# A change to a kernel

A Trainium2 kernel in raw Bass. Each change is traced through the code before it is run; then its result is given, and at the end why.

## The inputs

From the reference program:

~~~python
D_MODEL = 2048
BATCH = 1
SEQ = 256
DEPTH = 1
POOL_WIDTH = 1024
POOL_GROUPS = 4
POOL_WINDOWS = (2, 4, 8, 16)
POOL_GROUP_DIM = POOL_WIDTH // POOL_GROUPS
CONF_WIDTH = 1024
CONF_KERNEL = 31
SCONV_WIDTH = 1024
SCONV_KERNEL = 3
N_BRANCH = 3
OFF_POOL = POOL_WIDTH
OFF_CONF = OFF_POOL + 2 * CONF_WIDTH
OFF_SCONV = OFF_CONF + 3 * SCONV_WIDTH
D_IN = OFF_SCONV + N_BRANCH * D_MODEL
D_FF = 5504
FFN_KERNEL = 3
EPS = 1e-6
DEPTH_2 = 2
GRID_W = 64
CTX_LEN = 256
HD = 64
H_A = 8
D_A = H_A * HD
H_B = 12
HKV_B = 4
D_B = H_B * HD
KV_B = HKV_B * HD
H_C = 6
NOPE_C = 128
ROPE_DIM = 64
QK_C = NOPE_C + ROPE_DIM
V_C = 128
D_C = H_C * V_C
Q_LORA = 768
KV_LORA = 512
D_MIX = D_A + D_B + D_C
N_IN = 3 * D_A + D_B + 2 * KV_B + Q_LORA + KV_LORA + ROPE_DIM + D_MIX
NA_ROWS = 8
NA_COLS = 16
SW_WINDOW = 128
SW_BLOCK = 128
Q_BLOCK = 128
ROPE_BASE = 10000.0
ADA_SCALE = 0.5
NEG_INF = -1e30
_drawn_inputs = setup_inputs
def setup_inputs(seed=0):
    out = dict(first_inputs(seed))
    for name, value in second_inputs(seed + 1).items():
        if name != "x":
            out[name + "_2"] = value
    return out
def setup_inputs(seed=0):
    import zlib
    import numpy as np
    out = dict(_drawn_inputs(seed))
    spreads = {}
    factors = {'gate_b': 8.0,
     'pool_scale': 2.673,
     'conf_conv_b': 4.894,
     'conf_ln_g': 3.374,
     'conf_ln_b': 8.0,
     'ctx_2': 3.242,
     'norm_w_2': 8.0,
     'b_ada_2': 8.0,
     'qn_a_2': 8.0,
     'kn_a_2': 8.0,
     'rpb_a_2': 8.0,
     'qn_b_2': 8.0,
     'kn_b_2': 8.0,
     'sink_b_2': 8.0,
     'qa_norm_2': 8.0,
     'kva_norm_2': 8.0,
     'w_qb_2': 4.386,
     'qn_c_2': 8.0,
     'kn_c_2': 8.0}
    for name, (base, spread) in spreads.items():
        noise = np.random.default_rng([zlib.crc32(name.encode()), seed]).standard_normal(out[name].shape)
        drawn = base * np.exp(spread * noise) if base else spread * noise
        out[name] = __import__('jax').numpy.asarray(drawn.astype(out[name].dtype))
    for name, factor in factors.items():
        out[name] = (out[name] * factor).astype(out[name].dtype)
    return out
~~~

## The kernel

This version passes the check below. Parts that the changes do not touch are left out, as marked.

~~~python
from contextlib import ExitStack
import numpy as np
import concourse.bass as bass
from concourse import mybir
F32 = mybir.dt.float32
F32R = mybir.dt.float32r
ALU = mybir.AluOpType
ACT = mybir.ActivationFunctionType
AX_X = mybir.AxisListType.X
P = 128
D = 2048
S = 256
KD = D // P
EPS = 1e-6
SLOTS = 8
HI_SLOTS = 4
QW = 8 * P
BANKS = 4
# ... lines 19 to 34 left out
FF_GROUPS = FF_CH // FF_GROUP
FF_REST = FF_CH - FF_GROUPS * FF_GROUP
FF_K = 3
LAYERS = 2
HD = 64
H_A, H_B, HKV_B, H_C = 8, 12, 4, 6
QK_C = 192
# ... lines 42 to 54 left out
def weave(quarters, mods, before=0, lags=(0, 1, 2)):
# ... lines 56 to 76 left out
FFN_WEAVE = [weave([2] * 2 * FF_GROUP + [1] * KD, m, lags=(0, 3, 4)) for m in MOD_GROUPS]
REST_WEAVE = weave([2] * 2 * FF_REST + [1] * KD, [0] * (2 * FF_REST + KD))
Z_SPLIT = [(2, 6, 8), (4, 5, 7)]
# ... lines 80 to 84 left out
ROW_WEAVE = {name: weave([2] * len(m), m) for name, m in ROW_MODS.items()}
# ... lines 86 to 91 left out
Z_WEAVE = [weave([2] * Z_SPLIT[0][0], [0] * KD), weave([2] * Z_SPLIT[1][0], [0] * KD, Z_BEFORE)]
OUT_WEAVE = weave([2] * KD, MOD_OUT)
Z_MODS = [0, Z_BEFORE]
FFN_BLOCK = [sum(map(sum, MOD_GROUPS[:g])) // 8 for g in range(FF_GROUPS)]
FFN_AT = [3 * KD * g + 8 * FFN_BLOCK[g] for g in range(FF_GROUPS)]
# ... lines 97 to 119 left out
Q0, T0 = {}, {}
# ... lines 121 to 126 left out
    banks, free, last = [], [], {}
# ... lines 128 to 137 left out
BANK, FREE = _banks()
# ... lines 139 to 143 left out
def _converted():
    of = []
    for name, nq, _ in PHASES:
        own = set()
        if name == "ffn":
            own = {FFN_AT[g] + pos for g in range(FF_GROUPS) for e in FFN_WEAVE[g] for pos, _ in e["mods"]}
        elif name in ("z0", "z1"):
            l = int(name[1])
            own = {pos for e in Z_WEAVE[l] for pos, _ in e["pre"] + e["mods"]}
        elif name in ROW_WEAVE or name in ("c1", "out0"):
            own = {pos for e in ROW_WEAVE.get(name, C1_WEAVE if name == "c1" else OUT_WEAVE) for pos, _ in e["mods"]}
# ... lines 155 to 200 left out
def build(nc, stream, xT, ctxT, params, consts, natten, out):
    c_dram = nc.dram_tensor("c_dram", (2, P * KD), F32, kind="Internal").ap()
    resid = nc.dram_tensor("resid_dram", (P, KD * 2 * S), F32, kind="Internal").ap()
    KIB = 1024
# ... lines 205 to 210 left out
    def sb(name, shape, dt, where, off=0):
# ... lines 212 to 228 left out
    X = sb("X", [KD, 2 * S], F32, "x")
# ... lines 230 to 233 left out
    qkv = sb("qkv", [12, 2 * S], F32, "q")
    vtok = sb("vtok", [4, 6 * P], F32, "q", 24 * KIB)
    ckvcat = sb("ckvcat", [KV_LORA // P, 4 * S], F32R, "q", 22 * KIB)
    cqk = sb("cqk", [18, 2 * S], F32, "hcat")
# ... lines 238 to 252 left out
    kpe_sum = sb("kpe_sum", [8], F32, "small", o)[:, 0:4]; o += 8 * 4
# ... lines 254 to 287 left out
    csq = sb("csq", [4, 2 * S], F32, "q", 12 * KIB)
# ... lines 289 to 295 left out
    with ExitStack() as ctx:
        psum = ctx.enter_context(nc.psum_tensor("psum", [P, 8, 512], F32))
        def sem(name):
            return ctx.enter_context(nc.semaphore(name))
        raw_in = [sem(f"raw_in{i}") for i in range(SLOTS)]
        hi_ready = sem("hi_ready")
        lo_ready = sem("lo_ready")
        weights_used = sem("weights_used")
        psum_free = sem("psum_free")
# ... lines 305 to 331 left out
        cat_lo = sem("cat_lo")
# ... lines 333 to 366 left out
        t_ready = sem("t_ready")
        pt_ready = sem("pt_ready")
        o_ready = sem("o_ready")
        o_used = sem("o_used")
# ... lines 371 to 376 stand in the diff
        rk_ready = sem("rk_ready")
        spread_ready = sem("spread_ready")
        spread_used = sem("spread_used")
        ycat_hi = sem("ycat_hi")
# ... lines 381 to 402 left out
        ones = cv("ones")
        halves = cv("halves")
        jobs = []
        src_no = cat_no = pair_no = 0
        def job(name, srcs, n, width, scale=(), cat=(), after=None, roped=False, eps=EPS, at_=None, pairs=None):
# ... lines 408 to 419 left out
        JOBS_OF = {}
        def group(name, fill):
# ... lines 422 to 437 left out
        def running(name, acc, c, dst, pairs=None, eps=EPS):
# ... lines 439 to 445 left out
        def chunks_w(l):
            return 2 * S if l == 0 else S
        QROPE, KN, KR = 6, 9, 15
        LORA_SUMS = {"ckv": (3,), "cq": (2, 3)}
        LORA_ADDS = {"ckv": (0, 3), "cq": (3, 4)}
        LORA_BASE = {"ckv": 6, "cq": 0}
        def layer_jobs(l):
# ... lines 453 to 455 left out
            def heads(base, count, pname, width, roped):
# ... lines 457 to 480 left out
        ropes, ROPES_OF = [], {}
# ... lines 482 to 492 left out
        def projections(name, l):
            w = chunks_w(l)
            tiles_, items = [], {}
            def at_(u, *item):
                items.setdefault(u, []).append(item)
# ... lines 498 to 516 left out
            else:
                for t in range(11):
                    tiles_.append((Q0[f"c{l}"] + (C1_WEAVE if l else ROW_WEAVE["c0"])[t]["pos"], 2, 8, hcat, 0, 2 * S if t < 5 else w, qkv, t + 6 if t < 5 else t - 5))
                for t in range(12):
                    tiles_.append((Q0[f"kvb{l}"] + t, 1, 4, ckvcat, 0, 2 * S, cqk if t < 6 else qkv, KN + t if t < 6 else t - 6))
                for t in range(9):
                    tiles_.append((Q0[f"qb{l}"] + t, 1, 6, hcat, 10, w, cqk, QROPE + t // 3 if t % 3 == 0 else 2 * (t // 3) + t % 3 - 1))
                k0, v0, q0_ = 11, 17, 23
                ckv, cq = JOBS_OF[f"ckv{l}"][0], JOBS_OF[f"cq{l}"][0]
                if l == 0:
                    for m in range(4):
                        at_(m + 1, "part", ckv, m, m)
                    at_(5, "sum", ckv, 0, 1)
                    for m in range(6):
                        at_(6 + m, "part", cq, m, 5 + m)
                    at_(k0, "sum", cq, 0, 1)
                    at_(k0 + 1, "sum", cq, 1, 2)
                else:
                    at_(4, "sq", ckv, 0, 4, 3)
                    at_(5, "sum", ckv, 0, 4)
                    at_(9, "sq", cq, 0, 3, 7)
                    at_(10, "sum", cq, 0, 3)
                    at_(k0, "sq", cq, 3, 6, 10)
                    at_(k0 + 1, "sum", cq, 3, 6)
                at_(5, "fin", ckv)
                for m in range(5):
                    at_(6 + m, "cat", ckv, m)
                at_(k0 + 1, "fin", cq)
                at_(k0 + 1, "kpe")
# ... lines 546 to 590 stand in the diff
        Y_EARLY = 6
        Y_PLACE = KD - Y_EARLY
        tiles_of_c = [projections("c", l)[0] for l in range(LAYERS)]
        def copied(first, t):
            return first + t + 1 + BANKS
        pairs, PAIRS_OF = [], {}
        biases = []
        def pair_of(l, kind, c, qt):
            q0 = P * qt
            ctx_q = qt >= 2
            k0, nk = (S, S) if ctx_q else (0, 2 * S)
            nt = 2 * S // nk
            u = dict(no=len(pairs), kind=kind, c=c, nk=nk, nt=nt, k0=k0, q0=q0, bias=None, swa=None, sink=None,
                     scale=(QK_C if kind == "c" else HD) ** -0.5)
            halves_ = [slice(HD * a, HD * a + HD) for a in range(2)]
            def queries(ap):
                return [ap[:, q0 + P * t:q0 + P * t + P] for t in range(nt)]
            if kind == "a":
                u.update(qk=[[(queries(qkv[r, c, :]), qkv[r, 4 + c, k0:k0 + nk]) for r in halves_]], v=[P * c, P * c + HD],
                         nv=HD, y=X[:, c, q0:q0 + P * nt])
                if not ctx_q:
                    u["bias"] = len(biases)
                    biases.append((l, c, qt))
            elif kind == "b":
# ... lines 615 to 663 left out
        def _(sp):
# ... lines 665 to 667 left out
            def first(n):
                sp.wait_ge(weights_used, n + 1)
# ... lines 670 to 686 left out
            def load(n0, i):
                for k in range(SLOTS):
                    n = n0 + SLOTS * i + k
                    sp.wait_ge(weights_used, n + 1)
                    src = stream[n] if isinstance(n, int) else \
                        stream[bass.ds(n, 1)].rearrange("a p c -> p (a c)")
                    sp.dma_start(raw[:, k, :], src).then_inc(raw_in[k], 16)
            n = SLOTS
            while n < NQ:
# ... lines 696 to 702 left out
                else:
                    sp.wait_ge(weights_used, n + 1)
                    w = used(n, 0)
                    sp.dma_start(raw[:, n % SLOTS, 0:w], stream[n][:, 0:w]).then_inc(raw_in[n % SLOTS], 16)
# ... lines 707 to 713 left out
        def _(act):
            def hi(c, d=0):
# ... lines 716 to 719 left out
                act.wait_ge(raw_in[slot], 16 * (s // SLOTS + 1) + 16 // SLOTS * d)
                act.wait_ge(weights_used, (SQ[c - HI_SLOTS] + SLOTS if c >= HI_SLOTS else HI_SLOTS + c) + d + 1)
# ... lines 722 to 728 left out
            def squares(j, a, b):
                J = jobs[j]
                if J["name"] in SPLIT:
                    n, i = J["src0"], 2 * (split_no(j) % 2)
                    act.wait_ge(sq_used, n - (j > 0 and jobs[j - 1]["name"] in SPLIT))
                    act.activation(sq[:, i, 0:J["width"]], J["srcs"][0][0], ACT.Square)
                    act.drain()
                    act.activation(sq_hi[:, i + 1, 0:J["width"]], sq[:, i, 0:J["width"]], ACT.Copy).then_inc(sq_split, 1)
                    return
                for m in range(a, b):
# ... lines 739 to 743 left out
                    act.activation(sq[p0:p1, n % 4, 0:J["width"]], ap, ACT.Square).then_inc(sq_ready, 1)
            def lora_square(j, m):
                J = jobs[j]
                a0, adds = LORA_ADDS[J["name"]]
                src = qkv[:, LORA_BASE[J["name"]] + m, 0:J["width"]]
                if m == 0:
                    act.activation(J["srcs"][0][0], src, ACT.Square).then_inc(part_ready, 1)
                elif m <= adds:
# ... lines 752 to 754 left out
                    act.activation(sq[:, a % 2, 0:J["width"]], src, ACT.Square).then_inc(part_ready, 1)
                else:
                    act.wait_ge(part_used, a0 + adds)
                    act.wait_ge(sq_used, J["src0"] + 1)
                    act.activation(J["srcs"][1][0], src, ACT.Square).then_inc(sq_ready, 1)
# ... lines 760 to 773 left out
            def run_job(j):
                J = jobs[j]
# ... lines 776 to 841 left out
            for k in range(16):
                hi(C0["pool"] + k + AHEAD)
                if k % 2 == 1:
# ... lines 845 to 850 left out
                    act.drain().then_inc(psum_free, 1)
                    if t:
                        piece(PIECE["pooled"] + t - 1, 0, thirdcat, t - 1, 0)
            def sconv(i):
                for k in range(24):
# ... lines 856 to 860 left out
                    bank = (T0["sconv"] + k // 2) % BANKS
                    if k % 6 == 1:
                        of_tile(ACT.Copy, sig, bank, s, d, SIG["sconv"] + c, 4 * i, c0=S)
                    elif k % 2 == 1:
                        n = 2 * (4 * i + c) + (k % 6 == 5)
                        act.wait_ge(weights_used, s + d + SLOTS + 1)
                        if n >= 2:
                            act.wait_ge(sconv_added, n - 1)
                        act.activation(tmp[:, n % 2, S:2 * S], psum[:, bank, S:2 * S], ACT.Copy).then_inc(sconv_right, 1)
# ... lines 870 to 873 left out
            for k in range(2):
                hi(C0["mix"] + k + AHEAD)
                act.wait_ge(weights_used, Q0["mix"] + k + SLOTS + 1)
# ... lines 877 to 880 left out
            def branch(name, r):
                def body(i):
                    for k in range(24):
# ... lines 884 to 889 left out
                        if k % 3 == 2:
# ... lines 891 to 893 left out
                            if name != "br_c":
                                act.wait_ge(weights_used, s + d + SLOTS + 1)
# ... lines 896 to 929 left out
            def y_hi(l, g):
# ... lines 931 to 935 left out
                act.activation(hcat[:, at:at + b - a, 0:chunks_w(l)], X[:, a:b, 0:chunks_w(l)], ACT.Copy).then_inc(ycat_hi, 1)
            def col_root(l, g):
                act.wait_ge(mean_sq_ready, 6 * l + g + 1)
# ... lines 939 to 952 left out
            def ffn(weave_, c0, cb, n, g=0, at_=None, wide=None):
                for t, e in enumerate(weave_):
                    if wide is not None and 0 < t <= 2 * n:
                        ts = T0["ffn"] + 32 * wide + t - 1
                        act.wait_ge(weights_used, SQ[c0 + weave_[t - 1]["cpos"] + 1] + SLOTS + 1)
                        act.wait_ge(psum_free, BANKS + ts - 1)
                        act.activation(tmp[:, (t - 1) % 2, S:2 * S], psum[:, BANK[ts], S:2 * S], ACT.Copy).then_inc(up_right, 1)
# ... lines 960 to 1007 left out
            def projected(name, l):
                tiles_, items = projections(name, l)
                first = T0[f"{name}{l}"]
                for u, (s, nq) in enumerate(t[0:2] for t in tiles_):
# ... lines 1012 to 1017 left out
                        hi(SQ.index(s) + 1 + AHEAD)
                return items[len(tiles_):]
            def for_heads(todo, first, l):
                for it in sorted(todo, key=lambda it: it[0] not in ("sq", "part", "csq")):
# ... lines 1022 to 1038 stand in the diff
                        n = it[1]
                        act.wait_ge(vt_ready, n + 1)
                        act.activation(vtok[:, :, vts[n][1]:vts[n][1] + P],
                                       psum[:, 7, :].rearrange("p (t c) -> p t c", t=4),
                                       ACT.Copy).then_inc(vt_used, 1)
                    elif it[0] == "cat" and it[2] < len(jobs[it[1]]["cat"]):
                        cat_hi_part(jobs[it[1]], it[2])
                    elif it[0] == "sq":
                        act.wait_ge(psum_free, copied(first, it[4]))
                        squares(it[1], it[2], it[3])
# ... lines 1049 to 1054 stand in the diff
                minus, total, sink = column("minus", no), column("total", no), column("sink", no)
                act.wait_ge(max_ready, no + 1)
                if no >= 2:
                    act.wait_ge(t_ready, no - 1)
# ... lines 1059 to 1075 left out
            def gate(l, z):
                name, t = Z_TILE[l][z]
                of_tile(ACT.Tanh, tmp, BANK[T0[name] + t], SQ[C0[name] + 2 * t + 1], 0, SIG[f"z{l}"] + z, 0,
                        width=chunks_w(l), scale=0.5)
# ... lines 1080 to 1148 left out
        def _(vec):
            def fence():
                vec.drain()
# ... lines 1152 to 1162 left out
            def tile_done(s, d):
                vec.wait_ge(weights_used, s + d + SLOTS + 1)
            def axpy(dst, src, scalar):
                return vec.scalar_tensor_tensor(dst, src, scalar, dst, ALU.mult, ALU.add)
            def cat_lo_part(J, m):
# ... lines 1168 to 1176 left out
                last.then_inc(cat_lo, 1)
            def deviation(j, between=None):
                J = jobs[j]
# ... lines 1180 to 1196 left out
            def cat_chunk(j, m):
                J = jobs[j]
                if m < len(J["cat"]):
                    ap, parts, cat, k = J["cat"][m]
                    n = J["cat0"] + m
                    if m >= 2:
                        vec.wait_ge(cat_lo, n - 1)
# ... lines 1204 to 1304 left out
            for k in range(16):
                lo(C0["pool"] + k + AHEAD)
                if k % 2 == 1:
# ... lines 1308 to 1313 left out
                    shift, m, src = 1, 0, u
                    while shift < POOL_WINDOWS[t // 2]:
# ... lines 1316 to 1318 left out
                        shift, src = 2 * shift, upad[:, m, :]
# ... lines 1320 to 1327 left out
            def sconv(i):
                for k in range(24):
# ... lines 1330 to 1336 left out
                    bank = (T0["sconv"] + k // 2) % BANKS
                    if k % 6 == 1:
                        no = SIG["sconv"] + c
                        vec.wait_ge(sig_ready, no + 4 * i + 1)
                        vec.tensor_tensor(half[:, 2, :], psum[:, bank, 0:S], sig[:, no % 2, :], ALU.add).then_inc(psum_free, 1)
                        vec.drain().then_inc(sig_used, 1)
                    elif k % 2 == 1:
                        n = 2 * (4 * i + c) + (k % 6 == 5)
                        vec.wait_ge(sconv_right, n + 1)
                        vec.tensor_tensor(half[:, 3 * (n % 2), :], psum[:, bank, 0:S], tmp[:, n % 2, S:2 * S],
                                          ALU.add).then_inc(psum_free, 1)
# ... lines 1348 to 1366 left out
            for k in range(2):
                lo(C0["mix"] + k + AHEAD)
                for m in range(4):
                    t = 4 * k + m
                    vec.wait_ge(mixed_hi, t + 1)
                    vec.scalar_tensor_tensor(hcat[:, KB + t, 3 * S:4 * S], psum[:, BANK[T0["mix"] + t], 0:S],
                                             pv("pool_scale", t), hcat[:, KB + t, S:2 * S].bitcast(F32), ALU.mult,
                                             ALU.subtract).then_inc(psum_free, 1)
            vec.drain().then_inc(mixed_lo, 1)
            def branch(name):
                def body(i):
                    for k in range(24):
                        s, d = Q0[name] + k, 24 * i
                        lo(C0[name] + k + AHEAD, d)
                        if k % 3 == 1:
                            t = k // 3
                            vec.wait_ge(right_ready, SIG[name] - SIG["br_c"] + t + 8 * i + 1)
                            vec.tensor_tensor(right[:, t % 2, :], psum[:, (T0[name] + 2 * t) % BANKS, 0:S],
                                              right[:, t % 2, :], ALU.add).then_inc(psum_free, 1)
                            vec.drain().then_inc(logit_ready, 1)
                        if k % 3 == 2:
                            t = k // 3
                            no = SIG[name] + t
                            acc = pick(X, 8 * i + t, S, 2 * S)
                            product = psum[:, (T0[name] + 2 * t + 1) % BANKS, 0:S]
                            dst = acc if name == "br_c" else half[:, t % 2, :]
                            if name == "br_c":
                                tile_done(s, d)
                                vec.wait_ge(sig_ready, no + 8 * i + 1)
                                vec.tensor_tensor(dst, product, sig[:, no % 2, :], ALU.mult).then_inc(psum_free, 1)
                            else:
                                vec.wait_ge(branch_right, SIG[name] - SIG["br_a"] + t + 8 * i + 1)
                                vec.tensor_tensor(dst, product, tmp[:, 0, S:2 * S], ALU.add).then_inc(psum_free, 1)
# ... lines 1400 to 1407 left out
                            else:
                                n = PIECE["acc"] + t
                                vec.wait_ge(piece_lo, n + 8 * i + 1)
                                vec.tensor_tensor(tmp[:, n % 2, 0:S], acc, dst, ALU.add).then_inc(piece_ready, 1)
# ... lines 1412 to 1453 left out
            def y_lo(l, g):
                a, b = YCAT[g]
                w, at = chunks_w(l), (a + Y_PLACE) % KD
                vec.wait_ge(ycat_hi, len(YCAT) * l + g + 1)
                vec.tensor_tensor(hcat[:, at:at + b - a, 2 * S:2 * S + w], X[:, a:b, 0:w],
                                  hcat[:, at:at + b - a, 0:w].bitcast(F32), ALU.subtract).then_inc(ycat_lo, 1)
            def mean_squares(l, g):
# ... lines 1461 to 1482 stand in the diff
                else:
                    vec.reciprocal(st, st)
                    fence()
                    for dst, f in ((q_factor, QK_C ** -0.5), (q_minus, -QK_C ** -0.5)):
                        vec.tensor_scalar(dst[:, 2 * (g - 3):2 * (g - 3) + 2, 0:nb], st, f, None, ALU.mult)
                    fence()
            def scale_k(l, g):
                vec.wait_ge(spread_ready, 3 * l + g + 1)
                for h in range(2):
                    k, a = cqk[:, KN + 2 * g + h, :], HD * h
                    vec.scalar_tensor_tensor(k, k, qk_weight, psum[:, 7 - h, :], ALU.mult, ALU.mult)
                    kr = cqk[a:a + HD, KR + g, :]
                    last = vec.tensor_tensor(kr, kr, psum[a:a + HD, 7 - h, :], ALU.mult)
                last.then_inc(spread_used, 1)
            stage("acc_cat")
            def add_both(bank, j):
                xj = pick(X, j, 0, S)
                vec.tensor_tensor(xj, psum[:, bank, 0:S], xj, ALU.add)
                fence()
                vec.tensor_tensor(xj, psum[:, bank, S:2 * S], xj, ALU.add).then_inc(psum_free, 1)
                vec.drain().then_inc(x_tile, 1)
            def add_up(bank, j):
                xj = pick(X, j, 0, S)
                vec.tensor_tensor(xj, psum[:, bank, 0:S], xj, ALU.add).then_inc(psum_free, 1)
# ... lines 1507 to 1509 left out
            def add_halves(bank, j):
# ... lines 1511 to 1513 left out
                vec.tensor_tensor(xj, psum[:, bank, S:2 * S], xj, ALU.add).then_inc(psum_free, 1)
# ... lines 1515 to 1554 left out
            def ffn(weave_, c0, q0, t0, cb, block0, n, g=0, at_=None, wide=None):
                for t, e in enumerate(weave_):
# ... lines 1557 to 1565 left out
                    if t < 2 * n:
# ... lines 1567 to 1569 left out
                        if wide is None:
                            vec.tensor_tensor(up[:, :], psum[:, (t0 + t) % BANKS, 0:S], rst_of(JOBS_OF["norm2"][0]),
                                              ALU.mult).then_inc(psum_free, 1)
                        else:
                            vec.wait_ge(up_right, 2 * FF_GROUP * (wide - 1) + t + 1)
                            vec.tensor_tensor(up[:, :], psum[:, (t0 + t) % BANKS, 0:S], tmp[:, t % 2, S:2 * S],
                                              ALU.add).then_inc(psum_free, 1)
# ... lines 1577 to 1623 left out
            def gate0_products(name, e, out):
                for pos, a in e["mods"]:
# ... lines 1626 to 1628 left out
                    vec.wait_ge(raw_in[s % SLOTS], 16 * (s // SLOTS + 1))
# ... lines 1630 to 1636 left out
            def gate1_products(e):
                for pos, a in e["mods"]:
# ... lines 1639 to 1641 left out
                    vec.wait_ge(raw_in[s % SLOTS], 16 * (s // SLOTS + 1))
# ... lines 1643 to 1648 left out
            def square_low(j):
                w, i = jobs[j]["width"], 2 * (split_no(j) % 2)
# ... lines 1651 to 1653 left out
            def projected(name, l):
                tiles_, items = projections(name, l)
                for u, (s, nq) in enumerate(t[0:2] for t in tiles_):
# ... lines 1657 to 1667 left out
                    for_heads(items[u], l)
                    if nq == 2:
                        lo(SQ.index(s) + 1 + AHEAD)
                    w, dst, j = tiles_[u][5:8]
# ... lines 1672 to 1678 stand in the diff
                    if name == "c" and u == 26:
                        vec.drain().then_inc(c_first, 1)
                return items[len(tiles_):]
            def for_heads(todo, l):
                lows = [it[1] for it in todo if it[0] == "sqlo"]
                fins = [it for it in todo if it[0] == "fin"]
                for it in todo:
                    if it[0] == "sqlo" and not fins:
                        square_low(it[1])
                    elif it[0] == "fin":
                        deviation(it[1], between=(lambda: square_low(lows[0])) if lows else None)
                    elif it[0] == "kpe":
                        vec.tensor_tensor(qk_weight, pv("kn_cn", l), pv("qn_cn", l), ALU.mult)
                        vec.tensor_scalar(cqk[:, KR, :], qkv[:, 10, :], pv("kn_cr", l), None, ALU.mult)
                    elif it[0] == "rope":
# ... lines 1694 to 1696 left out
                        if r in ROPES_OF[f"b{l}"]:
# ... lines 1698 to 1701 left out
                            continue
# ... lines 1703 to 1769 left out
            def z_done(l, z):
# ... lines 1771 to 1773 left out
                vec.scalar_tensor_tensor(X[:, z, 0:w], tmp[:, no % 2, 0:w], 1.0, psum[:, BANK[T0[name] + t], 0:w], ALU.add,
                                         ALU.mult).then_inc(psum_free, 1)
# ... lines 1776 to 1806 left out
            for l in range(LAYERS):
# ... lines 1808 to 1876 left out
                def row_products(e):
                    for pos, a in e["mods"]:
                        s, (j, n, half_) = Q0["out0"] + pos, OUT_ROWS[a]
                        vec.wait_ge(raw_in[s % SLOTS], 16 * (s // SLOTS + 1))
                        for c in range(n):
                            part = gate_half[:, c, a // 2:a // 2 + 1]
# ... lines 1883 to 1912 left out
        def _(pe):
# ... lines 1914 to 1980 left out
            def first_two(name, ready):
                s, t, width = C0[name], T0[name], S
# ... lines 1983 to 2016 left out
            def sums(j, a, b):
                J = jobs[j]
# ... lines 2019 to 2030 left out
                for m in range(a, b):
                    _, sel, p0, p1 = J["srcs"][m]
                    n = J["src0"] + m
                    pe.wait_ge(sq_ready, n + 1)
                    src = J["srcs"][m][0] if J["at"] or added(j) else sq[p0:p1, n % 4, 0:w]
# ... lines 2036 to 2039 left out
            def cat_ready(j):
                J = jobs[j]
                pe.wait_ge(cat_lo, J["cat0"] + len(J["cat"]))
            pe.sem_inc(weights_used, SLOTS)
            HC = (hcat, 0, 2 * S, S)
            pe.wait_ge(psum_free, 1)
            for kk in range(KD):
# ... lines 2047 to 2053 left out
                if kk % 8 == 7:
                    last.then_inc(weights_used, 1)
# ... lines 2056 to 2065 left out
            for k in range(2):
                s = C0["mix"] + k
                pe.wait_ge(lo_ready, s + 1)
                for m in range(4):
                    t = 4 * k + m
                    pe.wait_ge(psum_free, FREE[T0["mix"] + t])
                    dst = psum[:, BANK[T0["mix"] + t], 0:S]
                    for c in range(2):
                        h, l_ = weight(s, P * (2 * m + c))
                        src = thirdcat[:, 2 * (t // 2) + c, :]
# ... lines 2076 to 2078 left out
                last.then_inc(weights_used, 1)
# ... lines 2080 to 2083 left out
            def branch_tile(s, ts, cat, c0, k0):
                pe.wait_ge(psum_free, FREE[ts])
# ... lines 2086 to 2091 left out
                last.then_inc(weights_used, 1)
# ... lines 2093 to 2105 left out
            def ln_at(t):
                if t == 1:
                    pe.wait_ge(conv_pool, 1)
                    pe.matmul(psum[:, 6, 0:S], ones, ln_sum[:, 0, :], start=True, stop=True).then_inc(mean_ready, 1)
                elif t == 7:
                    run_job(JOBS_OF["ln"][0])
            pe.wait_ge(piece_lo, PIECE["acc"] + 2)
# ... lines 2113 to 2117 left out
            wide_tile(C0["wo"], 0, T0["wo"], 0, S, ready=lambda q: pe.wait_ge(piece_lo, PIECE["acc"] + 8 * q + 8 + 2))
            tiles("wo", 16, 4, hcat, S, 2 * S, S, skip=1, wide=True)
            def down_tile(s, d, ts, td, nch):
                pe.wait_ge(psum_free, FREE[ts] + td)
# ... lines 2122 to 2124 left out
                last.then_inc(weights_used, 1)
            def late(q0, d, t0, td, nch, ready, halved, count):
                for first in (True, False):
                    if not first:
                        ready()
                    for t in range(count):
                        if first:
                            pe.wait_ge(psum_free, t0 + t + td + 1)
# ... lines 2133 to 2143 left out
                        if not first:
                            last.then_inc(weights_used, 1)
# ... lines 2146 to 2172 left out
            for g_ in range(FF_GROUPS):
                if g_ == 1:
                    pe.wait_ge(h2_lo, KD)
                ffn(FFN_WEAVE[g_], C0["ffn"] + FFN_C * g_, Q0["ffn"] + FFN_AT[g_], T0["ffn"] + 32 * g_,
                    FF_REST + FF_GROUP * g_, FFN_BLOCK[g_], FF_GROUP,
                    at_=JOBS_OF["hc0"][0] if g_ == FF_GROUPS - 2 else None, wide=0 < g_ < FF_GROUPS - 1, group=g_)
            def projected(name, l):
                tiles_, items = projections(name, l)
                first = T0[f"{name}{l}"]
                for u, (s, nq, nch, cat, k0, w) in enumerate(t[0:6] for t in tiles_):
# ... lines 2183 to 2186 left out
                    if name == "a" and l and u == 4:
                        ready = lambda q: pe.wait_ge(h_lo, jobs[JOBS_OF["hc1"][0]]["pair0"] + 4 * q + 4 + 2)
                    if name == "c" and u == 11:
                        cat_ready(JOBS_OF[f"ckv{l}"][0])
# ... lines 2191 to 2195 left out
                    tile(SQ.index(s), 0, first + u, 0, cat, 0, 2 * S, w, nq=nq, nch=nch, k0=k0, ready=ready,
                         rows=rows, rows_made=gate1_mods if l else gate0_mods, made=0 if l else ROWS0.get(f"{name}0", 0))
                return items[len(tiles_):]
            def for_heads(todo, first, l):
                for it in todo:
# ... lines 2201 to 2217 stand in the diff
                        pe.wait_ge(rk_ready, 3 * l + g + 1)
                        if g:
                            pe.wait_ge(spread_used, 3 * l + g)
                        else:
                            pe.wait_ge(vt_used, VTS_OF[f"c{l}"][0])
                        for h in range(2):
                            for b in range(4):
                                rk = col_stat[:, g, 4 * h + b:4 * h + b + 1].to_broadcast([P, P])
                                last = pe.transpose(psum[:, 7 - h, P * b:P * b + P], rk, cv("ident"))
                        last.then_inc(spread_ready, 1)
                    elif it[0] == "vt":
                        n, t = it[1], it[2]
                        pe.wait_ge(psum_free, copied(first, t))
# ... lines 2231 to 2294 left out
            def token_sums(j):
                J = jobs[j]
# ... lines 2297 to 2309 left out
            def last_out0(c, quarters=(0, 1), between=None):
                s, bank = C0["out0"] + OUT_WEAVE[-1]["cpos"], 5 if c else BANK[T0["out0"] + KD - 1]
                if not c:
                    pe.wait_ge(psum_free, FREE[T0["out0"] + KD - 1])
                for q in quarters:
                    pe.wait_ge(lo_ready, s + q + 1)
                    for k in range(8):
# ... lines 2317 to 2322 left out
                        if c and k == 7:
                            last.then_inc(weights_used, 1)
# ... lines 2325 to 2327 left out
            def out_chunks(l, t, a, b, rows=()):
                s, ts, w = C0[f"out{l}"] + 2 * t, T0[f"out{l}"] + t, chunks_w(l)
                dst = psum[:, BANK[ts], 0:w]
                if a == 0:
                    pe.wait_ge(psum_free, FREE[ts])
                for kk in range(a, b):
# ... lines 2334 to 2341 left out
                    if l:
                        last = wide_chunk(s + kk // 8, BANK[ts], 0, kk % 8, (kk + Y_PLACE) % KD, kk == 0, kk == KD - 1)
                        if kk % 8 == 7:
                            last.then_inc(weights_used, 1)
# ... lines 2346 to 2349 left out
                    if kk % 8 == 7:
                        last.then_inc(weights_used, 1 + (len(rows) if kk == KD - 1 else 0))
            for l in range(LAYERS):
                w = chunks_w(l)
                e = Z_WEAVE[l][0]
                if l == 0:
                    pe.wait_ge(h_lo, jobs[JOBS_OF["hc0"][0]]["pair0"] + KD // 2 + 2)
                    pe.wait_ge(psum_free, T0["z0"] + 2)
# ... lines 2358 to 2378 left out
                pe.wait_ge(psum_free, BANKS + 1 + max(t for t in q_tiles if BANK[t] in (S_BANK, S_BANK + 1)))
                for p in range(len(us) + 3):
# ... lines 2381 to 2389 left out
                    if p == 2:
                        pe.wait_ge(col_used, 6 * l + 6)
# ... lines 2392 to 2412 left out
        def _(pool):
            def piece(n, nb, cat, k, c0, loff):
                pool.wait_ge(piece_hi, n + nb + 1)
# ... lines 2416 to 2496 left out
            pool.wait_ge(weights_used, Q0["wo"] + 31 + SLOTS + 1)
# ... lines 2498 to 2518 left out
            def crow0_load(half_):
                src = c_dram[:, QW * half_:QW * half_ + QW].unsqueeze(0).to_broadcast([P, 2, QW])
                pool.dma_start(crow0[:, :, :], src).then_inc(crow0_in, 16)
            def rope(l, n):
                r = ROPES_OF[f"b{l}"][n]
# ... lines 2524 to 2530 left out
            def lora_adds(name, j):
                a0, adds = LORA_ADDS[name]
                acc, w = jobs[j]["srcs"][0][0], jobs[j]["width"]
                for m in range(1, adds + 1):
                    a = a0 + m - 1
                    pool.wait_ge(part_ready, (0 if name == "ckv" else 4) + m + 1)
# ... lines 2537 to 2542 stand in the diff
                pool.dma_start(r, X[:, :, 0:S]).then_inc(spilled, 16)
                if l == 0:
                    pool.wait_ge(c_stored, 16)
                    crow0_load(0)
                else:
                    pool.dma_start(crow1[:, :], c_dram[0].unsqueeze(0).to_broadcast([P, P * KD])).then_inc(crow1_in, 16)
                pool.wait_ge(vt_used, VTS_OF[f"a{l}"][1] + 1)
                biases_in(f"a{l}")
                for n in range(len(JOBS_OF[f"b{l}"])):
                    rope(l, n)
                if l == 0:
                    pool.wait_ge(gate0_mods, ROW_CHUNKS)
                    crow0_load(1)
                    for name in ("ckv", "cq"):
# ... lines 2557 to 2562 stand in the diff
                    pool.wait_ge(ycat_lo, len(YCAT) * l + done)
                    pool.dma_start(X[:, a:b, 0:S], r[:, a:b, :]).then_inc(resid_in[a // 8], 16)
                    if l == 0:
                        pool.dma_start(X[:, a:b, S:2 * S], ctxT[:, a:b, :]).then_inc(resid_in[a // 8], 16)
# ... lines 2567 to 2574 left out
def _quarters(w):
    k, m = w.shape
# ... lines 2577 to 2580 left out
def _stream(w):
    w_in = _quarters(w["w_in"][0])
    parts = []
    def put(a):
        parts.append(a.reshape(-1, P, QW))
# ... lines 2586 to 2615 left out
    for l in range(LAYERS):
        u = w["w_in_2"][l]
        qa, ka, va, qb, kb, vb, cq, ckv, kpe, z = np.split(
            u, [512, 1024, 1536, 2304, 2560, 2816, 3584, 4096, 4160], axis=1)
        zq = _quarters(np.concatenate([z[:, :512], _heads(z[:, 512:1280], 1), z[:, 1280:]], axis=1))
        na, nb = Z_SPLIT[l][0], sum(Z_SPLIT[l][:2])
# ... lines 2622 to 2669 left out
def _consts():
    ident = np.eye(P)
    ones = np.ones((P, P))
    halves = np.kron(np.eye(2), np.ones((HD, HD)))
# ... lines 2674 to 2719 left out
~~~

## The check

Each version is built for the chip and then run in the instruction-level simulator with its race detector on. The run must end, and the outputs must be finite and agree with the reference within bounds. A version can fail by a data race, a semaphore race, a deadlock, NaN or inf, wrong values, a read of memory that it has not written, or a refusal by the build. The simulator fills memory that was never written with NaN and refuses most reads of bytes that still belong to an earlier tile. The race detector takes semaphore waits and drains, with what follows from them, as order. Queue order serves between TensorE's matmuls and transposes, except in the row-tile case below; on another engine it does not order a compute instruction's write after an earlier compute instruction's read, whatever the distance. It also counts as data races, when nothing orders them, two engines on one PSUM bank and 32-partition quadrant, reads included; two matmuls from different row tiles of one tiling mode into one bank and quadrant; and two Pool instructions in which different Q7 cores both read or both write the same 16 partitions, the cores being counted from each operand's start partition. A wait on an engine's compute instruction covers its earlier compute instructions. Most reads of SBUF or PSUM bytes last written under another tensor's name are refused, padding included.

## Change 1, to the kernel above

~~~diff
--- before.py
+++ after.py
@@ -371,6 +371,8 @@
         bias_in = [sem(f"bias_in{i}") for i in range(BIASES)]
         csq_ready = sem("csq_ready")
         csq_used = sem("csq_used")
+        csq_rope = sem("csq_rope")
+        csq_folded = sem("csq_folded")
         col_used = sem("col_used")
         mean_sq_ready = sem("mean_sq_ready")
         root_ready = sem("root_ready")
@@ -546,45 +548,34 @@
                 at_(k0 + 1, "rope", ROPES_OF[f"kpe{l}"][0])
                 for m in range(7):
                     at_(k0 + 3 + m, "cat", cq, m)
-                n0 = CSQS * l
-                at_(k0, "csq", n0)
-                at_(k0 + 3, "col", n0)
-                for h in range(H_C):
-                    at_(k0 + 1 + h, "csq", n0 + 1 + h)
-                    at_(k0 + 3 + h, "col", n0 + 1 + h)
+                at_(k0, "csq", 0, "kpe")
+                at_(k0 + 3, "col", 0, "kpe")
+                for g in range(3):
+                    for h in range(2):
+                        at_(k0 + 1 + 2 * g + h, "csq", g, h)
+                    at_(k0 + 4 + 2 * g, "col", g, "heads")
                 for g in range(3):
                     at_(k0 + 4 + 2 * g, "kfin", g)
                     at_(k0 + 6 + 2 * g, "spread", g)
                 for n, v in enumerate(VTS_OF[f"c{l}"]):
                     at_(q0_ + n, "vt", v, v0 + n)
-                for i in range(9):
-                    at_(q0_ + i + 1, "csq", n0 + 7 + i)
-                    at_(q0_ + i + 2, "col", n0 + 7 + i)
-                    if i % 3 == 0:
-                        at_(q0_ + i + 1, "rope", ROPES_OF[f"qc{l}"][i // 3])
-                    if i % 3 == 2:
-                        at_(q0_ + i + 2, "qfin", i // 3)
+                for t in range(3):
+                    late_ = int(t < 2)
+                    for n, part in enumerate(("rope", 0, 1)):
+                        at_(q0_ + 3 * t + n + 1, "csq", 3 + t, part)
+                    at_(q0_ + 3 * t + 1, "rope", ROPES_OF[f"qc{l}"][t])
+                    at_(q0_ + 3 * t + 4 + late_, "col", 3 + t, "heads")
+                    at_(q0_ + 3 * t + 4 + late_, "qfin", t)
             order = ("sum", "kpe", "fin", "rope", "vt", "cat", "col", "kfin", "spread", "qfin", "sq", "part", "csq", "sqlo")
             for u in items:
                 items[u].sort(key=lambda it: order.index(it[0]))
             steps = max(len(tiles_), max(items) + 1)
             return tiles_, [items.get(u, []) for u in range(steps)]
-        CSQS = 16
-        csqs = []
-        for l in range(LAYERS):
-            w_ = chunks_w(l)
-            csqs.append(dict(l=l, src=qkv[:, 10, :], sel=halves[:, 0:1], col=24, width=2 * S, group=0, tile=4, psum=False))
-            for h in range(H_C):
-                csqs.append(dict(l=l, src=cqk[:, KN + h, :], sel=ones[:, 0:1], col=4 * (h % 2), width=2 * S, group=h // 2,
-                                 tile=11 + h, psum=False))
-            for i in range(9):
-                t, m = i // 3, i % 3
-                if m == 0:
-                    csqs.append(dict(l=l, src=psum[:, BANK[T0[f"qb{l}"] + i], 0:w_], sel=halves[:, 0::HD],
-                                     col=40, width=w_, group=3 + t, tile=23 + i, psum=True))
-                else:
-                    csqs.append(dict(l=l, src=cqk[:, 2 * t + m - 1, 0:w_], sel=ones[:, 0:1], col=32 + 4 * (m - 1), width=w_,
-                                     group=3 + t, tile=23 + i, psum=False))
+        CSQS, CSQ_PAIRS = 7, 6
+        def csq_width(l, p):
+            return 2 * S if p < 3 else chunks_w(l)
+        CSQ_SUM = [0, 1, 0, 0, 0, 0]
+        CSQ_ROPE = {3: 3, 4: 1, 5: 3}
         def col_bank(group):
             return 5 - group % 2
         YCAT = [(0, 2), (2, 4), (4, 6), (6, 10), (10, 12), (12, 14), (14, 16)]
@@ -1022,17 +1013,7 @@
                     if it[0] == "fin":
                         root(it[1])
                     elif it[0] == "csq":
-                        n, C = it[1], csqs[it[1]]
-                        if n == CSQS * l:
-                            ckv = jobs[JOBS_OF[f"ckv{l}"][0]]
-                            act.wait_ge(cat_lo, ckv["cat0"] + len(ckv["cat"]))
-                        if C["psum"]:
-                            act.wait_ge(weights_used, tiles_of_c[l][C["tile"]][0] + SLOTS + 1)
-                        else:
-                            act.wait_ge(psum_free, copied(first, C["tile"]))
-                        if n >= 4:
-                            act.wait_ge(csq_used, n - 3)
-                        act.activation(csq[:, n % 4, 0:C["width"]], C["src"], ACT.Square).then_inc(csq_ready, 1)
+                        head_squares(l, it[1], it[2], first)
                     elif it[0] in ("kfin", "qfin"):
                         col_root(l, it[1] + (3 if it[0] == "qfin" else 0))
                     elif it[0] == "vt":
@@ -1049,6 +1030,30 @@
                     elif it[0] == "part":
                         act.wait_ge(psum_free, copied(first, it[3]))
                         lora_square(it[1], it[2])
+            def head_squares(l, p, part, first):
+                w = csq_width(l, p)
+                if part == "kpe":
+                    ckv = jobs[JOBS_OF[f"ckv{l}"][0]]
+                    act.wait_ge(cat_lo, ckv["cat0"] + len(ckv["cat"]))
+                    act.wait_ge(psum_free, copied(first, 4))
+                    act.activation(csq[:, 3, :], qkv[:, 10, :], ACT.Square).then_inc(csq_ready, 1)
+                elif part == "rope":
+                    tile_ = 23 + 3 * (p - 3)
+                    act.wait_ge(weights_used, tiles_of_c[l][tile_][0] + SLOTS + 1)
+                    act.wait_ge(csq_used, CSQS * l + {3: 1, 4: 3, 5: 5}[p])
+                    act.activation(csq[:, CSQ_ROPE[p], 0:w], psum[:, BANK[first + tile_], 0:w], ACT.Square).then_inc(csq_rope, 1)
+                else:
+                    src = cqk[:, KN + 2 * p + part if p < 3 else 2 * (p - 3) + part, 0:w]
+                    act.wait_ge(psum_free, copied(first, 11 + 2 * p + part if p < 3 else 24 + 3 * (p - 3) + part))
+                    if part == 0 and (p >= 2 or l):
+                        act.wait_ge(csq_used, CSQS * l + (p + 1 if p >= 3 else p if p == 2 else 0))
+                    if part == 0 and (p or l):
+                        act.wait_ge(csq_folded, CSQ_PAIRS * l + p)
+                    a, b = HD * part, HD * (1 - part)
+                    act.activation(csq[a:a + HD, CSQ_SUM[p], 0:w], src[a:a + HD], ACT.Square)
+                    last = act.activation(csq[a:a + HD, 2, 0:w], src[b:b + HD], ACT.Square)
+                    if part == 1:
+                        last.then_inc(csq_ready, 1)
             def probabilities(no):
                 u = pairs[no]
                 nk, nt, qt = u["nk"], u["nt"], u["q0"] // P
@@ -1461,22 +1466,19 @@
                 n, bank = 6 * l + g, col_bank(g)
                 nb = 4 if g < 3 else chunks_w(l) // P
                 st = col_stat[:, g, :].rearrange("p (h b) -> p h b", h=2)[:, :, 0:nb]
-                heads = range(1 + 2 * g, 3 + 2 * g) if g < 3 else range(7 + 3 * (g - 3), 10 + 3 * (g - 3))
-                vec.wait_ge(csq_used, CSQS * l + heads[-1] + 1)
+                vec.wait_ge(csq_used, CSQS * l + g + 2)
+                own = psum[:, bank, 0:8] if g < 3 else psum[:, bank, 32:40]
+                own = own.rearrange("p (h b) -> p h b", h=2)[:, :, 0:nb]
                 if g == 0:
                     vec.tensor_copy(kpe_sum, psum[:, bank, 24:28])
                     fence()
                 if g < 3:
-                    own, other = psum[:, bank, 0:8], kpe_sum.unsqueeze(1).to_broadcast([P, 2, 4])
+                    vec.tensor_tensor(st, own, kpe_sum.unsqueeze(1).to_broadcast([P, 2, 4]), ALU.add).then_inc(col_used, 1)
+                    fence()
+                    vec.tensor_scalar(st, st, 1.0 / QK_C, EPS, ALU.mult, ALU.add).then_inc(mean_sq_ready, 1)
                 else:
-                    own, other = psum[:, bank, 32:40], psum[:, bank, 40:48].rearrange("p (h b) -> p h b", h=2)[:, :, 0:nb]
-                    vec.tensor_copy(st, other)
-                    fence()
-                    other = st
-                own = own.rearrange("p (h b) -> p h b", h=2)[:, :, 0:nb]
-                vec.tensor_tensor(st, own, other, ALU.add).then_inc(col_used, 1)
-                fence()
-                vec.tensor_scalar(st, st, 1.0 / QK_C, EPS, ALU.mult, ALU.add).then_inc(mean_sq_ready, 1)
+                    vec.tensor_scalar(st, own, 1.0 / QK_C, EPS, ALU.mult, ALU.add).then_inc(mean_sq_ready, 1)
+                    vec.drain().then_inc(col_used, 1)
                 vec.wait_ge(root_ready, n + 1)
                 if g < 3:
                     vec.reciprocal(st, st).then_inc(rk_ready, 1)
@@ -1672,7 +1674,7 @@
                     tile_done(s + nq - 1, 0)
                     ps = psum[:, BANK[T0[f"{name}{l}"] + u], 0:w]
                     if name == "c" and u >= 23 and (u - 23) % 3 == 0:
-                        vec.wait_ge(csq_ready, CSQS * l + 7 + u - 23 + 1)
+                        vec.wait_ge(csq_rope, 3 * l + (u - 23) // 3 + 1)
                         vec.tensor_scalar(dst[:, j, 0:w], ps, pv("qn_cr", l), None, ALU.mult).then_inc(psum_free, 1)
                     else:
                         vec.tensor_copy(dst[:, j, 0:w], ps).then_inc(psum_free, 1)
@@ -2201,17 +2203,24 @@
                     if it[0] == "sum":
                         sums(it[1], it[2], it[3])
                     elif it[0] == "col":
-                        n, C = it[1], csqs[it[1]]
-                        g = 6 * l + C["group"]
-                        pe.wait_ge(csq_ready, n + 1)
-                        if n == CSQS * l:
+                        p, heads_ = it[1], halves[:, 0::HD]
+                        if it[2] == "kpe":
+                            pe.wait_ge(csq_ready, CSQS * l + 1)
                             pe.wait_ge(stat_ready, JOBS_OF[f"cq{l}"][0] + 1)
-                        if C["group"] >= 2:
-                            pe.wait_ge(col_used, g - 1)
-                        for b in range(C["width"] // P):
-                            a = C["col"] + b
-                            last = pe.matmul(psum[:, col_bank(C["group"]), a:a + 4 * C["sel"].shape[-1]:4],
-                                             csq[:, n % 4, P * b:P * b + P], C["sel"], start=True, stop=True)
+                            for b in range(4):
+                                last = pe.matmul(psum[:, col_bank(0), 24 + b:25 + b], csq[:, 3, P * b:P * b + P], halves[:, 0:1],
+                                                 start=True, stop=True)
+                            last.then_inc(csq_used, 1)
+                            continue
+                        pe.wait_ge(csq_folded, CSQ_PAIRS * l + p + 1)
+                        if p >= 2:
+                            pe.wait_ge(col_used, 6 * l + p - 1)
+                        for b in range(csq_width(l, p) // P):
+                            a = b if p < 3 else 32 + b
+                            dst = psum[:, col_bank(p), a:a + 8:4]
+                            last = pe.matmul(dst, csq[:, CSQ_SUM[p], P * b:P * b + P], heads_, start=True, stop=p < 3)
+                            if p >= 3:
+                                last = pe.matmul(dst, csq[:, CSQ_ROPE[p], P * b:P * b + P], heads_, start=False, stop=True)
                         last.then_inc(csq_used, 1)
                     elif it[0] == "spread":
                         g = it[1]
@@ -2537,6 +2546,12 @@
                     pool.tensor_tensor(acc, acc, sq[:, a % 2, 0:w], ALU.add)
                     pool.drain().then_inc(part_used, 1)
                 pool.drain().then_inc(sq_ready, 1)
+            def head_folds(l):
+                for p in range(CSQ_PAIRS):
+                    w = csq_width(l, p)
+                    pool.wait_ge(csq_ready, CSQS * l + p + 2)
+                    acc = csq[:, CSQ_SUM[p], 0:w]
+                    pool.tensor_tensor(acc, acc, csq[:, 2, 0:w], ALU.add).then_inc(csq_folded, 1)
             for l in range(LAYERS):
                 r = resid.rearrange("p (k t) -> p k t", k=KD)[:, :, 0:S]
                 pool.wait_ge(vector_stage, STAGE["out0" if l else "x_ffn"])
@@ -2557,6 +2572,8 @@
                         lora_adds(name, JOBS_OF[f"{name}0"][0])
                     pool.wait_ge(gate0_mods, 2 * ROW_CHUNKS)
                     pool.dma_start(crow_ctx[:, :], c_dram[1].unsqueeze(0).to_broadcast([P, P * KD])).then_inc(crow_in, 16)
+                head_folds(l)
+                if l == 0:
                     pool.wait_ge(vt_used, VTS_OF["c0"][-1] + 1)
                     pool.dma_start(crow[:, :], c_dram[0].unsqueeze(0).to_broadcast([P, P * KD])).then_inc(crow_in, 16)
                 for a, b, done in ((0, 8, 4), (8, KD, len(YCAT))):
~~~

### Trace

1. Hunks in order.
 - Semaphores `csq_rope` and `csq_folded` are added.
 - The schedule now has one kpe square, then six pairs (three of K, three of Q). `CSQS` is 7, `CSQ_PAIRS` is 6, `CSQ_SUM` is `[0,1,0,0,0,0]` and `CSQ_ROPE` is `{3:3,4:1,5:3}`.
 - ACT gets `head_squares`, which writes csq slots 0 to 3.
 - DVE `mean_squares` waits on new counts, and for g>=3 reads one PSUM range.
 - The DVE rope tile copy waits on `csq_rope`.
 - PE "col" uses two-column matmuls into banks 5 and 4.
 - Pool gets `head_folds`, placed after the crow_ctx DMA in layer 0 and after the ropes in layer 1.

2. Arithmetic. For part 0, a=0 and b=64: `csq[0:64, SUM]` takes src[0:64] squared and `csq[0:64, 2]` takes src[64:128] squared. Part 1 fills partitions 64:128 with the second head, own half and other half. After the fold, partitions 0:64 sum to head 0 and 64:128 to head 1. `halves[:, 0::HD]` is two columns, 0 and 64, so the destination `a:a+8:4` receives head 0 at a and head 1 at a+4. This matches `(h b)` with b=4 over columns 0:8 and 32:40. In layer 1 the Q width is 256, so columns 32, 33, 36 and 37 are written, and `[:, :, 0:nb]` with nb=2 reads exactly those.

3. Sources. K rows are `KN + 2*p + part` = 9..14, written by kvb tiles 11..16; the wait is `copied(first, 11+2p+part)`. Q rows `2*(p-3)+part` come from qb tiles t%3=1,2, which are tiles 24+3(p-3)+part. Both agree. The rope tile 23+3(p-3) holds two heads of 64 rows, and halves separates them.

4. PSUM accumulation for p>=3: `start=True, stop=False` from SUM, then `start=False, stop=True` from ROPE into the same columns, with nothing between. The bits of those columns were just set, so the second adds. Per the Trainium skill's PSUM page a `first_mm` clears bits and not data, so earlier token columns, and kpe at 24:28, keep their values.

5. Counts per layer. csq_ready: kpe 1 + six = 7. csq_used: 1 + six = 7. csq_folded 6, csq_rope 3. Pool waits 7l+p+2: for p=0 that is 2, the first pair. DVE waits 7l+g+2: g=0 gives 2, g=5 gives 7. Each semaphore is incremented by one engine, so no other increment can stand in.

6. Slot 2 reuse. Does ACT overwrite it before Pool reads? Part 0 of pair p waits `csq_folded >= 6l+p`, which means fold p-1 has finished. Layer 1 p=0 waits 6. Part 1 touches only the other partitions of the same pair. Closed.

7. Slots 0, 1 and 3.
 - p=2 rewrites slot 0 after csq_used 2 (kpe, col 0). p=3 waits 4 (through col 2), p=4 waits 5, p=5 waits 6.
 - Slot 1: pair 1 writes it, col 1 is use 3, and rope 4 waits 3.
 - Slot 3: kpe is use 1 and rope 3 waits 1; rope 3 is read by col 3, use 5, and rope 5 waits 5.
 - In layer 1, p=0 waits 7, and slots 1 and 2 follow from that.

8. Layer 1 kpe writes slot 3 with no csq_used wait. Can it meet the layer 0 col 5 read? DVE `mean_squares` g=5 waited 7, and ACT `col_root` waited on `mean_sq_ready` 6 afterwards. That puts ACT behind the read by a semaphore chain.

9. csq lies at 12 KiB of "q", which is qkv rows 6 to 9 (ckv). The new code writes row 9 first. The kpe part waits for all ckv `cat_lo`, and DVE's low parts follow ACT's high parts. Phase c writes only rows 0..5 after tile 4 (`t - 5`, `t - 6`), with row 10 the kpe source. The layer 0 ACT square reads of rows 6..9 reach this wait through Pool, PE and DVE's fin. No later qkv read of rows 6..9 in this phase is printed.

10. Does PE order its ROPE slot read after ACT's write? It does not wait on csq_rope. The rope square is earlier on ACT than the part 1 increment, and Pool's wait on csq_ready covers it. csq_folded carries that to PE.

11. Pool in-place fold: one fold writes slot 0, the next on slot 0 comes only after PE's read, ACT's rewrite and csq_ready. All operands span 128 partitions from 0, so each core keeps its own. The increment sits on the tensor_tensor itself, and the GPSIMD page has completion mean the data has landed.

12. Deadlock, K part. ACT step 14 (1,0) needs fold 0, which needs ACT step 13. PE col 0 at step 15 needs fold 0. ACT step 16 (2,0) needs PE step 15 and fold 1, which is ACT step 15. DVE kfin 0 at step 15 needs col 0. All point backwards or to the same step.

13. Q part. ACT step 28 (4,0) waits csq_used 5, which is PE col 3 at step 28. Col 3 needs fold 3, from ACT step 26 and DVE's copy of tile 25, and `col_used >= 6l+2`. PE vt in step 28 sorts before col and needs only earlier work: DVE's copy of tile 22 (`psum_free`) and earlier vt_used. ACT step 30 rope 5 needs the same col 3. DVE's copy of tile 29 waits for that rope, but PE step 28 does not need it. ACT step 31 (5,0) needs col 4, PE step 31, from fold 4 at ACT step 29. PE tile 31 needs weights converted ahead; the same-step chain PE col, DVE mean, ACT root was already there for qfin. No cycle.

14. Pool placement in layer 0. Fold 0 stands behind `gate0_mods >= 2*ROW_CHUNKS`. ROW_MODS is left out; the printed code weaves rows only into the first 11 c0 tiles, while kvb and qb use plain positions, so the count should be met before step 12. crow now loads after fold 5; fold 5 needs ACT step 32 and no printed crow_in wait precedes that. The crow_in waiters are left out.

15. Banks. col p writes bank 5-p%2. p>=2 waits `col_used >= 6l+p-1`, so DVE's read of p-2 is over. g>=3 increments col_used by a drain after the read. kpe_sum is copied before g=0 increments col_used, and only columns 0:8 are rewritten. The rope tile's ACT read precedes DVE's through csq_rope: tiles 23, 26, 29 give 3l+1, +2, +3.

16. Operands. ACT moves 64 partitions between starts 0 and 64, both quadrant-aligned, in fp32 SBUF. Pool touches SBUF only. Two added semaphores against the semaphore limit cannot be totalled from the print.

17. Weighing: no fault was found. The riskiest access is ACT's reuse of slot 2 and slot 0 while Pool and PE still read, closed by `act.wait_ge(csq_folded, CSQ_PAIRS * l + p)` and the csq_used waits. What remains is the hidden gate0_mods and crow_in timing around Pool's queue, a possible deadlock. The forecast is a pass.

Verdict before the run: it passes the check (chance of passing: 83 in 100).

### Result

The version passed the check. It also gave the right result on a Trainium2 chip.

## Why change 1 passed

A near version deadlocked:

~~~text
DeadlockException: Deadlock detected!
simulate(): machine quiescent with 18 timeline(s) still parked — deadlock:
  Core 0: ACT waits for PE, PE waits for ACT.
  The program has branches, so an instruction said to be still to come may never run.
  Core 0: ACT is stuck at I-4615 (Activation, kernel.py:1042): csq_used (Sem184) is 4 and must be >= 5. PE I-27633 (Matmult, kernel.py:2221) wou
~~~

From that version to this one:

~~~diff
--- before.py
+++ after.py
@@ -575,4 +575,6 @@
         def csq_width(l, p):
             return 2 * S if p < 3 else chunks_w(l)
+        CSQ_SUM = [0, 1, 0, 0, 0, 0]
+        CSQ_ROPE = {3: 3, 4: 1, 5: 3}
         def col_bank(group):
             return 5 - group % 2
@@ -1039,15 +1041,15 @@
                     tile_ = 23 + 3 * (p - 3)
                     act.wait_ge(weights_used, tiles_of_c[l][tile_][0] + SLOTS + 1)
-                    act.wait_ge(csq_used, CSQS * l + (1 if p == 3 else p + 1))
-                    act.activation(csq[:, 3, 0:w], psum[:, BANK[first + tile_], 0:w], ACT.Square).then_inc(csq_rope, 1)
+                    act.wait_ge(csq_used, CSQS * l + {3: 1, 4: 3, 5: 5}[p])
+                    act.activation(csq[:, CSQ_ROPE[p], 0:w], psum[:, BANK[first + tile_], 0:w], ACT.Square).then_inc(csq_rope, 1)
                 else:
                     src = cqk[:, KN + 2 * p + part if p < 3 else 2 * (p - 3) + part, 0:w]
                     act.wait_ge(psum_free, copied(first, 11 + 2 * p + part if p < 3 else 24 + 3 * (p - 3) + part))
                     if part == 0 and (p >= 2 or l):
-                        act.wait_ge(csq_used, CSQS * l + (p if p >= 2 else 0))
+                        act.wait_ge(csq_used, CSQS * l + (p + 1 if p >= 3 else p if p == 2 else 0))
                     if part == 0 and (p or l):
                         act.wait_ge(csq_folded, CSQ_PAIRS * l + p)
                     a, b = HD * part, HD * (1 - part)
-                    act.activation(csq[a:a + HD, p % 2, 0:w], src[a:a + HD], ACT.Square)
+                    act.activation(csq[a:a + HD, CSQ_SUM[p], 0:w], src[a:a + HD], ACT.Square)
                     last = act.activation(csq[a:a + HD, 2, 0:w], src[b:b + HD], ACT.Square)
                     if part == 1:
@@ -2217,7 +2219,7 @@
                             a = b if p < 3 else 32 + b
                             dst = psum[:, col_bank(p), a:a + 8:4]
-                            last = pe.matmul(dst, csq[:, p % 2, P * b:P * b + P], heads_, start=True, stop=p < 3)
+                            last = pe.matmul(dst, csq[:, CSQ_SUM[p], P * b:P * b + P], heads_, start=True, stop=p < 3)
                             if p >= 3:
-                                last = pe.matmul(dst, csq[:, 3, P * b:P * b + P], heads_, start=False, stop=True)
+                                last = pe.matmul(dst, csq[:, CSQ_ROPE[p], P * b:P * b + P], heads_, start=False, stop=True)
                         last.then_inc(csq_used, 1)
                     elif it[0] == "spread":
@@ -2549,5 +2551,6 @@
                     w = csq_width(l, p)
                     pool.wait_ge(csq_ready, CSQS * l + p + 2)
-                    pool.tensor_tensor(csq[:, p % 2, 0:w], csq[:, p % 2, 0:w], csq[:, 2, 0:w], ALU.add).then_inc(csq_folded, 1)
+                    acc = csq[:, CSQ_SUM[p], 0:w]
+                    pool.tensor_tensor(acc, acc, csq[:, 2, 0:w], ALU.add).then_inc(csq_folded, 1)
             for l in range(LAYERS):
                 r = resid.rearrange("p (k t) -> p k t", k=KD)[:, :, 0:S]
~~~

The delicate place is the Q half, where a rope square of one pair is made before the column sums of the previous pair are issued. The schedule puts `"csq", 3 + t, "rope"` at steps 24, 27 and 30, and the `"col"` items at 28, 31 and 33.

In the near version every rope square went to slot 3, so the square for p=4, at step 27, waited for `p + 1`, which is 5. The fifth use in layer 0 is the column sum of p=3, which PE issues only at step 28. The message shows exactly this: ACT stuck with `csq_used` at 4, needing 5, while PE waits for ACT. The PE wait is not printed. It may be for weights that ACT converts after the stuck square, or for a `vt_used` count, since ACT's sort puts `"csq"` items before `"vt"` items of the same step.

Here `CSQ_ROPE = {3: 3, 4: 1, 5: 3}` moves that square to slot 1, and `{3: 1, 4: 3, 5: 5}[p]` asks only for use 3, the sum of p=1 at step 17. Slot 1 is free by then because `CSQ_SUM = [0, 1, 0, 0, 0, 0]` keeps every pair after p=1 in slot 0. Rope 5 at step 30 may wait for use 5, from step 28.

The deciding rule comes from the code: a wait must be met by work that does not itself stand behind the waiter. The message confirms it.

The trace in hindsight. The forecast was right. Steps 7 and 13 decided it. Step 7 has the slot and use numbers right, including "rope 4 waits 3", but it tests only reuse. Step 13 looks for cycles through (4,0), rope 5 and (5,0) and never places rope 4, which is at step 27 ahead of column sum 3 at step 28. That is the very spot where the near version stopped, so "No cycle" was reached with the closest case untested. Step 14 rested on the left-out row counts and crow_in waiters, and step 13 on left-out weight and vt waits; the pass settles those doubts for the simulator, and the chip run gave the right result.

To carry over. When a change reuses a few buffer slots across a step schedule, write for each write its step and the step of the read that its wait requires. A write placed before the read it waits for, where that read itself stands behind the write, needs another slot or another step for one of the two; if the slot changes, all its users (write, sum, wait count, and the fold where there is one) are moved together.
